# A change to a kernel

A Trainium2 kernel in raw Bass. Each change is traced through the code before it is run; then its result is given, and at the end why.

## The inputs

From the reference program:

~~~python
D_MODEL = 1024
BATCH = 1
SEQ = 128
DEPTH = 4
DEC_BATCH = 1
DEC_SEQ = 256
PAST_LEN = 128
GRID_W = 64
N_MIXERS = 4
N_LAYERS_POOL = (DEPTH + 3) // 4
N_LAYERS_SSD = (DEPTH + 2) // 4
N_LAYERS_CONV = (DEPTH + 1) // 4
N_LAYERS_ATTN = DEPTH // 4
N_MOD = 6
EPS = 1e-6
POOL_WINDOWS = (2, 4, 8, 16)
POOL_GROUP = D_MODEL // len(POOL_WINDOWS)
SSD_D_INNER = 2 * D_MODEL
SSD_HEAD_DIM = 64
SSD_HEADS = SSD_D_INNER // SSD_HEAD_DIM
SSD_GROUPS = 8
SSD_STATE = 128
SSD_CONV = 3
SSD_CHUNK = 128
SSD_GN = SSD_GROUPS * SSD_STATE
SSD_CONV_DIM = SSD_D_INNER + 2 * SSD_GN
SSD_IN_DIM = SSD_D_INNER + SSD_CONV_DIM + 2 * SSD_HEADS
CONF_KERNEL = 31
ATTN_HEADS = 8
ATTN_KV_HEADS = 2
ATTN_HEAD_DIM = 128
ROPE_THETA = 10000.0
Q_BLOCK = 128
FFN_DIM = 2816
FFN_CONV = 3
kernel_name = 'hybrid_diffusion_prefix_trunk_step'
~~~

The reference program's inputs, by name, type and shape:

~~~text
x_prompt: float32 [1, 128, 1024]
x_sample: float32 [1, 256, 1024]
state_ssd: float32 [1, 1, 2, 32, 64, 128]
cache_k: float32 [1, 1, 128, 2, 128]
cache_v: float32 [1, 1, 128, 2, 128]
c: float32 [1, 1024]
c_ctx: float32 [1024]
w_mod: float32 [4, 1024, 6144]
b_mod: float32 [4, 6144]
norm_g: float32 [4, 4, 1024]
pool_w: float32 [1, 4, 256, 256]
pool_scale: float32 [1, 1024]
ssd_w_in: float32 [1, 1024, 6208]
ssd_conv_w: float32 [1, 3, 4096]
ssd_conv_b: float32 [1, 4096]
ssd_dt_bias: float32 [1, 2, 32]
ssd_a_log: float32 [1, 2, 32]
ssd_d: float32 [1, 2, 32]
ssd_norm_g: float32 [1, 2048]
ssd_w_out: float32 [1, 2048, 1024]
conf_w_in: float32 [1, 1024, 2048]
conf_b_in: float32 [1, 2048]
conf_dw: float32 [1, 31, 1024]
conf_dw_b: float32 [1, 1024]
conf_ln_g: float32 [1, 1024]
conf_ln_b: float32 [1, 1024]
conf_w_out: float32 [1, 1024, 1024]
conf_b_out: float32 [1, 1024]
attn_w_qkv: float32 [1, 1024, 1536]
attn_q_g: float32 [1, 128]
attn_k_g: float32 [1, 128]
attn_w_o: float32 [1, 1024, 1024]
ffn_w_in: float32 [4, 1024, 5632]
ffn_dw: float32 [4, 3, 5632]
ffn_dw_b: float32 [4, 5632]
ffn_w_out: float32 [4, 2816, 1024]
~~~

## The kernel

This version passes the check below. Parts that the changes do not touch are left out, as marked.

~~~python
from contextlib import ExitStack
import numpy as np
import concourse.bass as bass
from concourse import mybir
F32 = mybir.dt.float32
F32R = mybir.dt.float32r
BF16 = mybir.dt.bfloat16
ALU = mybir.AluOpType
ACT = mybir.ActivationFunctionType
AX = mybir.AxisListType
P = 128
D = 1024
KD = D // P
CTX, LAT = 128, 256
LAT0 = CTX + 1
COLS = CTX + 1 + LAT + 1
AT = [0, LAT0, LAT0 + P]
# ... lines 18 to 28 left out
SSD_HEADS, HEAD = 32, 64
GROUPS, STATE = 8, 128
HPG = SSD_HEADS // GROUPS
GW = HPG * HEAD
# ... lines 33 to 40 stand in the diff
DT_LEAST = 1e-37
TAPS31 = 31
REACH = TAPS31 // 2
CGAP = REACH + CTX + REACH + 1 + LAT + REACH
CGAP_AT = [REACH, 2 * REACH + 1 + CTX]
CONVOLVED = CGAP - TAPS31 + 1
CONV_DVE = 3
CONV_PE = KD - CONV_DVE
QUARTER = 4
LANES = P // QUARTER
TAP_GROUPS = -(-TAPS31 // QUARTER)
SHIFTED = CONVOLVED + QUARTER * (TAP_GROUPS - 1)
# ... lines 53 to 58 stand in the diff
C_TAPS = CONV_DVE * TAPS31
C_BIN = C_TAPS + CONV_PE * QUARTER * TAP_GROUPS
C_DWB, C_LNG, C_LNB, C_ALL = (C_BIN + k * KD for k in (2, 3, 4, 5))
AH, AKV, AD = 8, 2, 128
REP = AH // AKV
PAST = 128
# ... lines 65 to 88 left out
def plan():
# ... lines 90 to 101 left out
    for s in order:
# ... lines 103 to 106 left out
        for _ in range(s.chunks):
            owner.append(s)
            dve += not s.name.startswith("conf")
            dve_at.append(dve)
    return {s.name: s for s in order}, order, owner, dve_at
def mod_plan():
    total = 6 * DEPTH
    phases = [list(range(START_VECTORS))]
    while phases[-1][-1] + 1 < total:
        first = phases[-1][-1] + 1
        phases.append(list(range(first, min(first + END_VECTORS, total))))
    slot, uses, before, last, count = [], [], [], {}, {}
    for n, vectors in enumerate(phases):
        for i in range(MOD_PIECES * len(vectors)):
            s = i % (MOD_SLOTS if n else START_SLOTS)
            count[s] = count.get(s, 0) + 1
            slot.append(s)
            uses.append(count[s])
            before.append(last.get(s))
            last[s] = len(slot) - 1
    return phases, slot, uses, before
def build_trunk(nc, a, out):
# ... lines 129 to 131 left out
    with ExitStack() as ctx:
        def sb(name, shape, dt=F32, stack=ctx):
            return stack.enter_context(nc.sbuf_tensor(name, shape, dt))
        def sem(name):
# ... lines 136 to 141 stand in the diff
        raw = sb("raw", [P, SLOTS, WIDE])
        w_hi = sb("w_hi", [P, SLOTS, WIDE], F32R)
        w_lo = sb("w_lo", [P, SLOTS, WIDE], F32R)
        mod_raw = sb("mod_raw", [P, 2, 2 * D])
        gb = sb("gb", [P, 2, D])
        rowc = sb("rowc", [P, D])
        with ExitStack() as part:
# ... lines 149 to 172 left out
        with ExitStack() as part:
# ... lines 174 to 177 left out
        with ExitStack() as part:
# ... lines 179 to 182 left out
        with ExitStack() as part:
            mod_base = sb("mod_base", [P, MOD_SLOTS - 2, 2 * D], F32, part)
        with ExitStack() as part:
            sb("g_under", [P, KF, 2, COLS], F32, part)
            mod_acc = sb("mod_acc", [P, 2 * D], F32, part)
        with ExitStack() as part:
            sb("mod_row0_under", [P, len(WINDOWS), POOL_W], F32, part)
            mod_row0 = sb("mod_row0", [P, 2, 2 * D], F32, part)
        with ExitStack() as part:
            mod_y = []
            for i, count in enumerate((2, 3, 2)):
                with ExitStack() as under:
# ... lines 195 to 197 left out
        with ExitStack() as part:
            zt = sb("zt", [P, KI, COLS], F32, part)
            xbc = sb("xbc", [P, CONV_TILES, COLS], F32, part)
            state0 = sb("state0", [P, 2, 2, GW], F32, part)
# ... lines 202 to 205 left out
        with ExitStack() as part:
# ... lines 207 to 209 left out
        with ExitStack() as part:
            conf_tab = sb("conf_tab", [P, C_ALL], F32, part)
# ... lines 212 to 215 left out
            tap_diag = sb("tap_diag", [P, CONV_PE, QUARTER, TAP_GROUPS, LANES], F32, part)
            glu = sb("glu", [P, KD, GLU_W], F32, part)
            convolved = sb("convolved", [P, KD, CONVOLVED], F32, part)
        with ExitStack() as part:
# ... lines 220 to 234 left out
        glu_dram = nc.dram_tensor("glu_dram", [CONV_PE, P, GLU_W], F32, kind="Internal").ap()
        rows_dram = nc.dram_tensor("rows_dram", [2 + 2 * DEPTH, 16 * P], F32, kind="Internal").ap()
        g_hi, g_lo = g[:, :, 0, :], g[:, :, 1, :]
        flat_mod = mod_raw[:, :, :].rearrange("p s n -> p (s n)")
        flat_gb = gb[:, :, :].rearrange("p s n -> p (s n)")
        flat_wk = wk[:, :, :].rearrange("p s n -> p (s n)")
        flat_stage = stage[:, :, :, :].rearrange("p s k n -> p (s k n)")
# ... lines 242 to 257 stand in the diff
        ln_sq = flat_wk[:, 0:4 * CONVOLVED].rearrange("p (s n) -> p s n", s=4)
        ln_std = flat_stage[:, 0:CONVOLVED]
        ln_inv = flat_stage[:, 512:512 + CONVOLVED]
        pair = [ctx.enter_context(nc.psum_tensor(f"pair{i}", [P, 1024], F32)) for i in range(4)]
        def bank(i):
            return pair[i // 2][:, i % 2 * 512:(i % 2 + 1) * 512]
# ... lines 264 to 326 left out
        s_copied = sem("s_copied")
        s_cum = sem("s_cum")
        s_cexp = sem("s_cexp")
        s_seg = sem("s_seg")
        s_sum = sem("s_sum")
        s_rows = sem("s_rows")
        s_exp = sem("s_exp")
        s_w = sem("s_w")
# ... lines 335 to 338 left out
        s_y = sem("s_y")
# ... lines 340 to 348 left out
        ssd_std_ready = sem("ssd_std_ready")
        ssd_inv_ready = sem("ssd_inv_ready")
        conf_loaded = sem("conf_loaded")
# ... lines 352 to 357 stand in the diff
        pe_conv = sem("pe_conv")
        ln_sum = sem("ln_sum")
        ln_centred = sem("ln_centred")
# ... lines 361 to 399 left out
            return s.width if s.name.startswith("conf") else s.width // 2
        def event(t, c):
# ... lines 402 to 407 stand in the diff
        def last_unit(e):
            return e < event(2 * DEPTH - 1, 0)
# ... lines 410 to 422 left out
        def seg_bank(u, d):
            return bank((2, 3, 7)[(2 * u + d) % 3])
        def latent_step(v):
            return 3 * (v // 2) + 1 + v % 2
# ... lines 427 to 461 left out
        def _(sp):
# ... lines 463 to 478 left out
            def load_gate(t):
# ... lines 480 to 482 left out
                sp.dma_start(gb[:, :, :].rearrange("p s n -> p (s n)"),
                             rows_dram[2 + t:3 + t, :].broadcast_to([P, 2 * D])).then_inc(gb_loaded, 16)
# ... lines 485 to 491 left out
            sp.dma_start(rowc[:, :], a["pool_scale"].broadcast_to([P, D])).then_inc(loaded0, 16)
# ... lines 493 to 498 left out
            for r in range(2):
                sp.wait_ge(row_stored[r], 16)
                sp.dma_start(row0[:, r, :, :].rearrange("p s n -> p (s n)"),
                             rows_dram[r:r + 1, :].broadcast_to([P, 2 * D])).then_inc(row0_loaded, 16)
# ... lines 503 to 518 left out
            def scan_traffic():
                for g in range(GROUPS):
                    if g >= 2:
                        sp.wait_ge(s_y, 3 * (g - 2) + 3)
# ... lines 523 to 528 left out
                    if g >= 1:
                        sp.wait_ge(s_taken, 3 * (g - 1) + 1)
                        sp.dma_start(out["state"][:, :, (g - 1) * GW:g * GW], state_new).then_inc(state_stored, 16)
                sp.wait_ge(s_taken, 3 * (GROUPS - 1) + 1)
                sp.dma_start(out["state"][:, :, (GROUPS - 1) * GW:], state_new).then_inc(state_stored, 16)
# ... lines 534 to 537 left out
            for n, s in enumerate(order[1:], 1):
# ... lines 539 to 576 left out
                elif s.name == "conf_in":
                    load_to(s.n0 + 10)
                    load_gate(4)
                    sp.dma_start(rowc[:, :], a["conf_out_b"].broadcast_to([P, D])).then_inc(rowc_loaded, 16)
                    load_ends(4, 0, 1)
                    for k in range(CONV_PE):
# ... lines 583 to 620 left out
        def _(pool):
# ... lines 622 to 630 left out
            def unit_low(t, c):
                e, cols = event(t, c), slice(AT[c], AT[c] + P)
# ... lines 633 to 655 left out
            def scan_pool():
                for g, c, u, v in steps():
                    pool.wait_ge(s_copied, u + 1)
                    xt = turned[u % SCAN_SLOTS][:, P:P + GW].rearrange("p (h q) -> p h q", h=HPG)
                    if u:
                        pool.wait_ge(s_state, u)
                    for d in state_dirs(c):
                        h0 = d * SSD_HEADS + g * HPG
                        ins = pool.tensor_tensor(x_end[:, d, :].rearrange("p (h q) -> p h q", h=HPG), xt,
                                                 to_end[:, c, h0:h0 + HPG].unsqueeze(2).broadcast_to([P, HPG, HEAD]),
                                                 ALU.mult)
                    ins.then_inc(s_xend, 1)
# ... lines 668 to 674 stand in the diff
            def ssd_end():
                n0 = lin["ssd_out"].n0
                for m in range(KI):
                    low_to(n0 + SLOTS + max(0, m - 6) // 2)
                    pool.wait_ge(y_sq_ready, m + 1)
                    if m == 1:
                        pool.wait_ge(state_stored, 16 * GROUPS)
                        pool.tensor_tensor(ssd_sum, ssd_sq[:, 0, :], ssd_sq[:, 1, :], ALU.add).then_inc(y_sq_added, 1)
                    elif m:
                        pool.wait_ge(y_sq_added, m - 1)
                        pool.tensor_tensor(ssd_sum, ssd_sum, ssd_sq[:, m % 4, :], ALU.add).then_inc(y_sq_added, 1)
                low_to(n0 + KI)
            def conf_pool():
# ... lines 688 to 691 left out
                for k, (_, w, _) in enumerate(STREAMS):
                    pool.memset(glu[:, :, end:CGAP_AT[k]], 0.0)
                    end = CGAP_AT[k] + w
                pool.memset(glu[:, :, end:], 0.0).then_inc(glu_ready, 1)
                for m in range(KD):
                    low_to(n0 + 2 * m + 5)
                    pool.wait_ge(evac, EVAC_CONF + 2 * m + 2)
                    for c0, w, k in STREAMS:
                        pool.tensor_tensor(glu[:, m, CGAP_AT[k]:CGAP_AT[k] + w], linear_half[:, m % HALF_SLOTS, c0:c0 + w],
                                           gate_half[:, m % HALF_SLOTS, c0:c0 + w], ALU.mult).then_inc(glu_ready, 1)
                    low_to(n0 + 2 * m + 6)
            def rope_pool():
                n0 = lin["qk"].n0
                pool.wait_ge(attn_loaded, 32)
                for i, t in enumerate(QK_ORDER):
                    low_to(n0 + i + 5)
                    pool.wait_ge(qk_normed, i + 1)
                    to = q_turned[:, t, :] if t < AH else k_all[:, t - AH, PAST:]
                    pool.tensor_tensor(to, qkv[:, t, LAT0:LAT0 + LAT], attn_tab[:, A_COS:A_COS + LAT],
# ... lines 711 to 732 left out
        def _(act):
            done = [0]
            def round_to(n):
                while done[0] < min(n, chunks):
# ... lines 737 to 741 left out
                    act.activation(w_hi[:, m % SLOTS, 0:w], raw[:, m % SLOTS, 0:w], ACT.Copy).then_inc(w_rounded, 1)
# ... lines 743 to 782 left out
            def unit_high(t, c):
                e, cols = event(t, c), slice(AT[c], AT[c] + P)
                act.wait_ge(stage_act, e + 1)
                act.wait_ge(stage_dve, e + 1)
                act.activation(h_hi[:, :, cols], stage[:, e % 2, :, :], ACT.Copy).then_inc(h_hi_ready, 1)
# ... lines 788 to 803 left out
            def copy_row(r):
# ... lines 805 to 807 left out
                act.activation(grow[:, r % 2, :], ROW_BANK[0:16, 0:P], ACT.Copy).then_inc(row_copied, 1)
# ... lines 809 to 811 left out
            def ffn_in(l):
                s = lin[f"ffn_in{l}"]
                p0 = l * PAIRS
                for j in range(FFN_TILES):
                    c, pr = s.conv0 + j, j // 2
                    if j % 2 == 0 and j:
                        act.wait_ge(gate_ready, p0 + pr)
                        act.activation(g_hi[:, pr - 1, :], gate[:, (pr - 1) % 2, :], ACT.Copy).then_inc(g_hi_ready, 1)
# ... lines 820 to 829 left out
                act.activation(g_hi[:, PAIRS - 1, :], gate[:, (PAIRS - 1) % 2, :], ACT.Copy).then_inc(g_hi_ready, 1)
# ... lines 831 to 849 left out
            def dt_prepare():
                act.activation(rowc[:, 960:1024], dt_rows[:, 1, :], ACT.Exp).then_inc(dt_act, 1)
                act.wait_ge(w_used, lin["ssd_dt"].n0 + 1)
                act.activation(dt_columns, bank(7)[0:NDT, 0:COLS], ACT.Copy).then_inc(evac, 1)
# ... lines 854 to 856 left out
                act.activation(rowc[:, 576:768], rowc[:, 384:576], ACT.Exp, scale=-1.0).then_inc(dt_act, 1)
                for m in range(1, KI):
# ... lines 859 to 862 left out
                    if m == 6:
                        act.wait_ge(z_dt, DT_DVE - 1)
                        act.activation(to_end, to_end, ACT.Exp).then_inc(dt_act, 1)
                        act.activation(full_decay, full_decay, ACT.Exp).then_inc(dt_act, 1)
                        act.wait_ge(dt_pe, 3)
                        act.activation(cum_rows[:, :, :], bank(4)[:, 0:3 * P].rearrange("p (c i) -> p c i", c=3),
                                       ACT.Copy).then_inc(dt_act, 1)
# ... lines 870 to 885 stand in the diff
                            ins = act.activation(to[:, hs], seg_bank(u, d)[:, hs], ACT.Exp, bias=shift[:, c, col:col + 1])
                        ins.then_inc(s_exp, 1)
# ... lines 888 to 901 left out
            def conf_mix():
                s = lin["conf_in"]
                act.wait_ge(conf_loaded, 16)
                def conv_evac(k):
                    m = CONV_DVE + k
                    act.wait_ge(pe_tap, k + 1)
                    act.activation(convolved[:, m, :], bank(4 + k % 2)[:, 0:CONVOLVED], ACT.Identity,
                                   bias=conf_tab[:, C_DWB + m:C_DWB + m + 1]).then_inc(pe_conv, 1)
# ... lines 910 to 915 stand in the diff
                        conv_evac(done_conv)
                        done_conv += 1
# ... lines 918 to 921 left out
                    act.activation((linear_half, gate_half)[gated][:, tile % HALF_SLOTS, :], tile_bank(m)[:, 0:COLS],
                                   ACT.Sigmoid if gated else ACT.Identity, bias=conf_tab[:, C_BIN + m:C_BIN + m + 1]
                                   ).then_inc(evac, 1)
                    if m == 3:
                        copy_row(6)
# ... lines 927 to 935 stand in the diff
                        act.wait_ge(ln_sq_sum, m - 3)
                    act.activation(ln_sq[:, m % 4, :], convolved[:, m, :], ACT.Square).then_inc(ln_sq_ready, 1)
                act.wait_ge(ln_sq_sum, KD)
                act.activation(ln_std, bank(7)[:, 0:CONVOLVED], ACT.Sqrt, scale=1.0 / D,
                               bias=eps_col[:, 0:1]).then_inc(ln_std_ready, 1)
                for m in range(KD + 1):
                    if m < KD:
                        act.wait_ge(ln_scaled, m + 1)
                        act.activation(convolved[:, m, :], convolved[:, m, :], ACT.Silu,
                                       scale=conf_tab[:, C_LNG + m:C_LNG + m + 1],
                                       bias=conf_tab[:, C_LNB + m:C_LNB + m + 1]).then_inc(mid_ready, 1)
                    if m:
                        act.wait_ge(mid_ready, m)
                        for c0, w, k in STREAMS:
                            ins = act.activation(h_hi[:, m - 1, c0:c0 + w],
                                                 convolved[:, m - 1, CONVOLVED_AT[k]:CONVOLVED_AT[k] + w], ACT.Copy)
                        ins.then_inc(mid_hi, 1)
            def qk_mix():
                s = lin["qk"]
                for i in range(QK + 1):
                    if i < QK:
                        t = QK_ORDER[i]
                        act.wait_ge(w_used, s.n0 + i + 1)
                        act.activation(qkv[:, t, :], tile_bank(i)[:, 0:COLS], ACT.Copy)
# ... lines 960 to 972 left out
                for c in range(3):
# ... lines 974 to 977 left out
                    act.activation(v_rows[:, c, :], bank(c)[:, 0:AKV * AD], ACT.Copy).then_inc(v_copied, 1)
                round_to(lin["attn_out"].n0 + SLOTS)
            def attn_act():
                for u in range(3 * AH + 3):
                    if u < 3 * AH:
# ... lines 983 to 987 left out
                        act.activation(prob[:, u % 2, 0:w], bank(u % 2)[:, 0:w], ACT.Exp, scale=SCALE,
                                       bias=neg_max[:, u % 2:u % 2 + 1], accum_out=row_sum[:, u % 2:u % 2 + 1]
                                       ).then_inc(att_exp, 1)
                    if 2 <= u < 3 * AH + 2:
# ... lines 992 to 996 left out
                        act.activation(prob_t[:, b % 2, 0:w], bank(2 + b % 2)[:, 0:w], ACT.Copy).then_inc(att_pt, 1)
                    if u >= 3:
# ... lines 999 to 1001 left out
                        act.activation(h_hi[:, h, AT[c]:AT[c] + P], bank(4 + b % 2)[:, 0:P], ACT.Copy).then_inc(att_hi, 1)
# ... lines 1003 to 1014 left out
            for k in range(KD):
                act.wait_ge(pooled, k + 1)
                act.activation(h_hi[:, k, :], bank(6 + k % 2)[:, 0:COLS], ACT.Copy).then_inc(pooled_hi, 1)
            transition(0, lin["ffn_in0"].n0)
            for l in range(DEPTH):
# ... lines 1020 to 1038 left out
                if l + 1 < DEPTH:
                    transition(2 * l + 1, lin[["ssd_conv", "conf_in", "qk"][l]].n0)
                    if l == 1:
                        act.wait_ge(mod_used, end_pieces(3)[-1] + 1)
                        act.dma_start(conf_tab[:, :], a["conf_tab"]).then_inc(conf_loaded, 16)
# ... lines 1044 to 1051 left out
        def _(vec):
# ... lines 1053 to 1065 left out
            def mod_vector(i):
# ... lines 1067 to 1073 left out
                vec.tensor_tensor(modc[:, l % 2, v, :, :], mod_turned[:, i % 2, :, 0:2].rearrange("p t s -> p s t"),
                                  b_mod[:, l, v, :].unsqueeze(1).broadcast_to([P, 2, KD]), ALU.add).then_inc(mod_done, 1)
            def coefficient(l, part):
# ... lines 1077 to 1079 left out
                if part % 2 == 0:
                    vec.scalar_tensor_tensor(out=coef[:, l % 2, part, :, :], in0=modc[:, l % 2, v, :, :], scalar=1.0,
                                             in1=gain, op0=ALU.add, op1=ALU.mult).then_inc(coef_ready, 1)
# ... lines 1083 to 1100 left out
            def weigh(t, c):
                e, s = event(t, c), STREAM[c]
                to = wk[:, e % 2, :]
# ... lines 1104 to 1108 left out
                if t in (0, 4):
                    if t == 4:
                        vec.wait_ge(rowc_loaded, 16)
                    vec.tensor_tensor(to, src, rowc[:, :], ALU.add if t else ALU.mult).then_inc(pre_ready, 1)
# ... lines 1113 to 1115 left out
                vec.tensor_tensor(to, src, gb[:, s, :], ALU.mult).then_inc(weighed, 1)
            def residual(t, c):
# ... lines 1118 to 1123 left out
                vec.scalar_tensor_tensor(out=x[:, c, :], in0=wk[:, e % 2, :], scalar=inv[:, i:i + 1], in1=x[:, c, :],
                                         op0=ALU.mult, op1=ALU.add).then_inc(x_ready, 1)
# ... lines 1126 to 1168 left out
            def ffn_in(l):
                s = lin[f"ffn_in{l}"]
                p0 = l * PAIRS
                for j in range(FFN_TILES):
# ... lines 1173 to 1175 left out
                    vec.scalar_tensor_tensor(out=acc[:, j % 4, 1:COLS], in0=b[:, 0:COLS - 1], scalar=taps[:, l, j, 0:1],
                                             in1=acc[:, j % 4, 1:COLS], op0=ALU.mult, op1=ALU.add).then_inc(tap_first, 1)
# ... lines 1178 to 1182 left out
                    vec.scalar_tensor_tensor(out=acc[:, j % 4, 0:COLS - 1], in0=b[:, 1:COLS], scalar=taps[:, l, j, 2:3],
                                             in1=acc[:, j % 4, 0:COLS - 1], op0=ALU.mult, op1=ALU.add).then_inc(conv_done, 1)
# ... lines 1185 to 1193 left out
            def ssd_conv():
                s = lin["ssd_conv"]
                for j in range(CONV_TILES):
# ... lines 1197 to 1199 left out
                    vec.scalar_tensor_tensor(out=xbc[:, j, 1:COLS], in0=b[:, 0:COLS - 1], scalar=ssd_taps[:, j, 0:1],
                                             in1=xbc[:, j, 1:COLS], op0=ALU.mult, op1=ALU.add).then_inc(tap_first, 1)
                    vec.wait_ge(tap_first, c + 1)
                    vec.scalar_tensor_tensor(out=xbc[:, j, 0:COLS - 1], in0=b[:, 1:COLS], scalar=ssd_taps[:, j, 2:3],
                                             in1=xbc[:, j, 0:COLS - 1], op0=ALU.mult, op1=ALU.add).then_inc(conv_done, 1)
                    low_to(s.n0 + j + 5)
                low_to(lin["ssd_z"].n0 + 4)
            def dt_prepare():
# ... lines 1208 to 1212 left out
                r, v, mag, e, q = (rowc[:, j * 192:(j + 1) * 192] for j in range(5))
                v3 = v.rearrange("p (c h) -> p c h", c=3)
                vec.wait_ge(dt_pe, 1)
                link(vec.tensor_tensor(v3, bank(6)[:, 0:192].rearrange("p (c h) -> p c h", c=3),
                                       dt_rows[:, 0, :].unsqueeze(1).broadcast_to([P, 3, NDT]), ALU.add))
# ... lines 1218 to 1220 left out
                link(vec.tensor_scalar(r, e, 2.0, None, ALU.add))
# ... lines 1222 to 1225 left out
                for k in (13, 11, 9, 7, 5, 3):
                    link(vec.scalar_tensor_tensor(out=q, in0=q, scalar=1.0 / k, in1=mag, op0=ALU.add, op1=ALU.mult))
                link(vec.scalar_tensor_tensor(out=q, in0=q, scalar=1.0, in1=r, op0=ALU.add, op1=ALU.mult))
                link(vec.tensor_scalar(v, v, 0.0, None, ALU.max))
                flat_dt = dtv[:, :, :].rearrange("p c h -> p (c h)")
                link(vec.scalar_tensor_tensor(out=flat_dt, in0=q, scalar=2.0, in1=v, op0=ALU.mult, op1=ALU.add))
                link(vec.scalar_tensor_tensor(out=adt, in0=rowc[:, 960:1024].unsqueeze(1).broadcast_to([P, 3, NDT]),
# ... lines 1233 to 1236 left out
                ch.did(vec.tensor_tensor(head_row[:, :].rearrange("p (d h) -> p d h", d=2), halves[:, :, 0, :],
                                         halves[:, :, 1, :], ALU.add))
# ... lines 1239 to 1246 left out
                ch.did(vec.scalar_tensor_tensor(out=shift[:, :, :], in0=cum, scalar=-1.0,
                                                in1=log_dt.rearrange("p (c h) -> p c h", c=3), op0=ALU.mult, op1=ALU.add))
# ... lines 1249 to 1259 left out
            def scan_dve():
                skip = ssd_cols[:, 0, :]
                ch.did(vec.tensor_tensor(skip, skip, ssd_cols[:, 1, :], ALU.add))
                ch.wait()
                def output(g, c, u):
                    vec.wait_ge(s_y, u + 1)
                    c0 = AT[c]
                    for t in range(2):
                        k = 2 * g + t
                        ins = vec.scalar_tensor_tensor(
                            out=xbc[:, k, c0:c0 + P], in0=xbc[:, k, c0:c0 + P], scalar=skip[:, k:k + 1],
                            in1=bank(4 + u % 2)[:, t * P:(t + 1) * P], op0=ALU.mult, op1=ALU.add)
# ... lines 1272 to 1275 left out
                def take_state(g, c, u):
# ... lines 1277 to 1280 left out
                        vec.tensor_copy(state_new, bank(6).rearrange("p (d n) -> p d n", d=2)).then_inc(s_taken, 1)
                        return
                    d = c - 1
# ... lines 1284 to 1312 stand in the diff
                take_state(*ALL_STEPS[-1][:3])
                for step in ALL_STEPS[-SCAN_LAG:]:
                    output(*step[:3])
            def ssd_end():
                n0 = lin["ssd_out"].n0
                vec.wait_ge(s_out, 3 * GROUPS)
                vec.wait_ge(s_y, 3 * GROUPS)
# ... lines 1320 to 1333 left out
            def conf_mix():
                vec.wait_ge(conf_loaded, 16)
                ch.did(vec.tensor_tensor(ident4[:, :], ident[:, 0:LANES], ident[:, LANES:2 * LANES], ALU.add))
                for q in range(2, QUARTER):
                    ch.wait()
                    ch.did(vec.tensor_tensor(ident4[:, :], ident4[:, :], ident[:, q * LANES:(q + 1) * LANES], ALU.add))
                ch.wait()
                for k in range(CONV_PE):
                    at = C_TAPS + k * QUARTER * TAP_GROUPS
                    width = QUARTER * TAP_GROUPS
                    vec.tensor_tensor(tap_diag[:, k, :, :, :].rearrange("p q t c -> p (q t) c"),
                                      ident4[:, :].unsqueeze(1).broadcast_to([P, width, LANES]),
                                      conf_tab[:, at:at + width].unsqueeze(2).broadcast_to([P, width, LANES]),
                                      ALU.mult).then_inc(diag_ready, 1)
                low_to(lin["conf_in"].n0 + 2 * KD + SLOTS)
                for group in CONV_GROUPS:
                    size = len(group)
# ... lines 1351 to 1365 stand in the diff
                                             in1=convolved[:, m, :], op0=ALU.mult, op1=ALU.add).then_inc(ln_centred, 1)
                vec.wait_ge(ln_std_ready, 1)
                vec.reciprocal(ln_inv, ln_std).then_inc(ln_inv_ready, 1)
# ... lines 1369 to 1371 left out
                for m in range(KD + 2):
                    if m < KD:
                        vec.tensor_tensor(convolved[:, m, :], convolved[:, m, :], ln_inv, ALU.mult).then_inc(ln_scaled, 1)
                    if m >= 2:
                        t = m - 2
                        vec.wait_ge(mid_hi, t + 1)
                        for c0, w, k in STREAMS:
                            ins = vec.tensor_tensor(h_lo[:, t, c0:c0 + w],
                                                    convolved[:, t, CONVOLVED_AT[k]:CONVOLVED_AT[k] + w],
# ... lines 1381 to 1383 left out
            def qk_mix():
                n0 = lin["qk"].n0
                vec.wait_ge(attn_loaded, 32)
                def rotate(i):
# ... lines 1388 to 1393 left out
                    to = q_turned[:, t, :] if t < AH else k_all[:, t - AH, PAST:]
                    vec.wait_ge(qk_cos, i + 1)
                    vec.wait_ge(qk_sin, i + 1)
                    vec.tensor_tensor(to, to, rot_sin[:, i % 2, :], ALU.add).then_inc(qk_turned, 1)
# ... lines 1398 to 1411 left out
            def attn_dve():
                def o_low(b):
                    h, c = b // 3, b % 3
                    vec.wait_ge(att_hi, b + 1)
                    cols = slice(AT[c], AT[c] + P)
# ... lines 1417 to 1458 left out
            for c in range(3):
# ... lines 1460 to 1462 left out
                vec.tensor_tensor(h_rows[:, c, :], h_rows[:, c, :], row0[:, 1, STREAM[c], :], ALU.add).then_inc(rows_ready, 1)
# ... lines 1464 to 1497 left out
        def _(ten):
# ... lines 1499 to 1501 left out
            def mod_piece(p):
# ... lines 1503 to 1507 left out
                to = mod_bank(i)
# ... lines 1509 to 1558 left out
            def out_part(hi, lo, k, n, c, first, last):
                cols = slice(AT[c], AT[c] + P)
                for half in range(2):
                    to = bank(2 * c + half)
# ... lines 1563 to 1565 left out
                    ins = ten.matmul(to, hi[:, k, cols], wl, start=False, stop=last)
# ... lines 1567 to 1620 left out
            def dt_prepare():
# ... lines 1622 to 1626 left out
                for c in range(3):
                    ins = ten.transpose(bank(6)[:, c * NDT:(c + 1) * NDT], dt_columns[:, AT[c]:AT[c] + P],
# ... lines 1629 to 1633 left out
                for d in range(2):
                    hs = slice(d * SSD_HEADS, (d + 1) * SSD_HEADS)
                    ten.matmul(cum[:, :, hs], tri[:, d, :], adt[:, :, hs], start=True, stop=True, skip_group_check=True)
                ten.matmul(bank(5)[:, 192:384], ones[:, :], adt.rearrange("p c h -> p (c h)"),
                           start=True, stop=True, skip_group_check=True).then_inc(dt_pe, 1)
                for c in range(3):
                    for d in range(2):
                        hs = slice(d * SSD_HEADS, (d + 1) * SSD_HEADS)
                        for rows in range(2 * d, 2 * d + 2):
                            ins = ten.matmul(bank(4)[rows * SSD_HEADS:(rows + 1) * SSD_HEADS, c * P:(c + 1) * P],
                                             adt[:, c, hs], tri[:, d, :], start=True, stop=True, skip_group_check=True)
# ... lines 1645 to 1647 left out
            def scan_pe():
                def output(g, c, u, v, heads):
                    if heads[0] == 0:
                        if u >= 2:
                            ten.wait_ge(s_out, u - 1)
                        ten.wait_ge(s_w, u + 1)
                        ten.wait_ge(s_copied, u + 1)
# ... lines 1655 to 1659 left out
                    for h in heads:
                        o = b[HEAD * (h % 2):HEAD * (h % 2 + 1), h // 2 * P:(h // 2 + 1) * P]
                        hs, ws = slice(h * HEAD, (h + 1) * HEAD), slice(h * P, (h + 1) * P)
# ... lines 1663 to 1670 stand in the diff
                        ins.then_inc(s_y, 1)
                def outside_of(u, d):
                    ten.matmul(seg_bank(u, d), ident_r[:, :], outside[:, d, :].unsqueeze(1).broadcast_to([P, HPG, P]),
                               start=False, stop=True, skip_group_check=True).then_inc(s_seg, 1)
                def states(c, u):
                    ten.wait_ge(s_copied, u + 1)
# ... lines 1677 to 1679 left out
                    for d in state_dirs(c):
                        ins = ten.matmul(bank(6)[:, d * GW:(d + 1) * GW], turned[u % SCAN_SLOTS][:, 0:P], x_end[:, d, :],
                                         start=True, stop=True, skip_group_check=True)
                    ins.then_inc(s_state, 1)
                ten.wait_ge(xbc_ready, CONV_TILES)
                ten.wait_ge(s_rows, 2)
                for g, c, u, v in steps():
# ... lines 1687 to 1692 stand in the diff
                    for t in range(2):
                        ten.transpose(b[:, (t + 1) * P:(t + 2) * P], xbc[:, 2 * g + t, cols], ident[:, :])
                    ten.matmul(b[:, 3 * P:], xbc[:, KI + g, cols], xbc[:, KI + GROUPS + g, cols],
                               start=True, stop=True).then_inc(s_turned, 1)
                    if u:
                        states((u - 1) % 3, u - 1)
# ... lines 1699 to 1705 stand in the diff
                                             cum_rows[:, c, :], start=h == 0, stop=False, skip_group_check=True)
                        ins.then_inc(s_cum, 1)
                        if not c:
                            outside_of(u, d)
                    for d in range(2):
                        if u >= SCAN_LAG:
                            output(*ALL_STEPS[u - SCAN_LAG], range(2 * d, 2 * d + 2))
                        if c:
                            ten.wait_ge(s_cexp, 2 * v + d + 1)
                            outside_of(u, d)
                states(2, 3 * GROUPS - 1)
                for step in ALL_STEPS[-SCAN_LAG:]:
                    output(*step, range(HPG))
            def ssd():
# ... lines 1720 to 1728 left out
                def ready(k):
                    ten.wait_ge(y_lo_ready, k + 1)
                    if k == KI - TAIL:
                        ten.wait_ge(y_sq_added, KI - 1)
                        for c in range(3):
                            ins = ten.matmul(bank(6)[:, c:c + 1], ssd_sum[:, AT[c]:AT[c] + P], ones[:, 0:1], start=True,
                                             stop=True, skip_group_check=True)
                        ins.then_inc(y_sum, 1)
                def free(c):
                    ten.wait_ge(s_out, 3 * GROUPS)
                    ten.wait_ge(s_taken, 3 * GROUPS)
                    ten.wait_ge(s_w, 3 * GROUPS)
                out_product(sums, 2, y_hi, y_lo, ready, free)
            def conf():
                s = lin["conf_in"]
                in_start(3)
                def conv(k):
# ... lines 1746 to 1750 left out
                    for t in range(TAP_GROUPS):
                        for q in range(QUARTER):
                            ins = ten.matmul(b[q * LANES:(q + 1) * LANES, 0:CONVOLVED], tap_diag[:, k, q, t, :],
                                             shifted[:, k % SHIFT_SLOTS, q, QUARTER * t:QUARTER * t + CONVOLVED],
                                             start=t == 0, stop=t == TAP_GROUPS - 1, skip_group_check=True)
                    ins.then_inc(pe_tap, 1)
                def mean_part(m, first, last):
# ... lines 1758 to 1764 stand in the diff
                    if j >= 4:
                        ten.wait_ge(evac, EVAC_CONF + j - 3)
                    in_tile(s, j, 3)
                    if conv_behind(j) is not None:
                        conv(conv_behind(j))
# ... lines 1770 to 1775 stand in the diff
                    ins = mean_part(m, False, m == CONV_DVE - 1)
                ins.then_inc(ln_sum, 1)
                for m in range(KD):
                    ten.wait_ge(ln_sq_ready, m + 1)
                    ten.matmul(bank(7)[:, 0:CONVOLVED], ones[:, :], ln_sq[:, m % 4, :], start=m == 0, stop=m == KD - 1
# ... lines 1781 to 1783 left out
                def free(c):
                    ten.wait_ge(pe_conv, CONV_PE)
                    ten.wait_ge(evac, EVAC_CONF + 2 * KD)
                out_product(lin["conf_out"], 4, h_hi, h_lo, ready, free)
            def attn():
# ... lines 1789 to 1817 left out
                for c in range(3):
                    cols = slice(AT[c], AT[c] + P)
# ... lines 1820 to 1877 left out
            def pool_mix():
# ... lines 1879 to 1904 left out
                for c in range(3):
# ... lines 1906 to 1910 left out
                    for g in range(4):
                        to = pair[c][:, g * 256:(g + 1) * 256]
# ... lines 1913 to 2034 left out
~~~

## The check

Each version is built for the chip and then run in the instruction-level simulator with its race detector on. The run must end, and the outputs must be finite and agree with the reference within bounds. A version can fail by a data race, a semaphore race, a deadlock, NaN or inf, wrong values, a read of memory that it has not written, or a refusal by the build. The simulator fills memory that was never written with NaN and refuses most reads of bytes that still belong to an earlier tile.

## Change 1, to the kernel above

~~~diff
--- before.py
+++ after.py
@@ -33,8 +33,9 @@
 KI = INNER // P
 CONV_TILES = KI + 2 * GROUPS
 NDT = 2 * SSD_HEADS
-SCAN_LAG = 2
+SCAN_LAG = 3
 SCAN_SLOTS = SCAN_LAG + 1
+C_SLOTS = 3
 DT_ADT = 18
 DT_DVE = DT_ADT + 3
 FAR = 2.0 ** 100
@@ -53,6 +54,7 @@
 GLU_W = SHIFTED + QUARTER
 SHIFT_SLOTS = 3
 CONV_BEHIND = 7
+TAPS_OUT_BEHIND = 13
 CONV_GROUPS = [(0, 1), (2,)]
 HALF_SLOTS = 3
 CONVOLVED_AT = [at - REACH for at in CGAP_AT]
@@ -136,6 +138,8 @@
             return ctx.enter_context(nc.semaphore(name))
         x = sb("x", [P, 3, D])
         h_hi = sb("h_hi", [P, KD, COLS], F32R)
+        with ExitStack() as part:
+            under_h_lo = sb("under_h_lo", [P, KD, COLS], F32, part)
         h_lo = sb("h_lo", [P, KD, COLS], F32R)
         wk = sb("wk", [P, 2, D])
         stage = sb("stage", [P, 2, KD, P])
@@ -242,16 +246,16 @@
         def by_dir(ap):
             return ap.rearrange("p (d n) -> p d n", d=2)
         decay = [flat_mod[:, k * 512:(k + 1) * 512] for k in range(SCAN_SLOTS)]
-        decay_back = [flat_mod[:, 1536 + k * 512:2048 + k * 512] for k in range(2)]
-        c_scaled = [by_dir(flat_mod[:, 3072:4096]), by_dir(flat_gb[:, 1024:2048])]
-        turned = [flat_gb[:, 0:512], flat_gb[:, 512:1024], flat_wk[:, 0:512]]
+        one_way = [[flat_mod[:, 2048 + d * 1024 + k * 512:2560 + d * 1024 + k * 512] for d in range(2)] for k in range(2)]
+        c_scaled = [by_dir(flat_gb[:, 1024:2048]), by_dir(flat_wk[:, 512:1536]), by_dir(rowc[:, :])]
+        turned = [flat_gb[:, 0:512], flat_gb[:, 512:1024], flat_wk[:, 0:512], flat_stage[:, 1408:1920]]
         adt = flat_wk[:, 512:704].rearrange("p (c h) -> p c h", c=3)
         log_dt = flat_wk[:, 704:896]
         x_end = by_dir(flat_wk[:, 1536:2048])
         state_new = by_dir(flat_stage[:, 0:512])
         to_end = flat_stage[:, 512:704].rearrange("p (c h) -> p c h", c=3)
         full_decay = flat_stage[:, 704:896].rearrange("p (c h) -> p c h", c=3)
-        state1 = by_dir(flat_stage[:, 896:1408])
+        state1 = [[under_h_lo[:, 2 * k + d, AT[1]:AT[1] + GW] for d in range(2)] for k in range(2)]
         dt_columns = flat_stage[0:NDT, 1408:1408 + COLS]
         ssd_sq = flat_wk[:, 0:4 * COLS].rearrange("p (s n) -> p s n", s=4)
         ssd_sum = flat_stage[:, 0:COLS]
@@ -352,6 +356,7 @@
         glu_ready = sem("glu_ready")
         conf_tap = sem("conf_tap")
         shift_loaded = [sem(f"shift_loaded{i}") for i in range(SHIFT_SLOTS)]
+        tap_copied = sem("tap_copied")
         glu_stored = [sem(f"glu_stored{i}") for i in range(SHIFT_SLOTS)]
         diag_ready = sem("diag_ready")
         pe_tap = sem("pe_tap")
@@ -402,6 +407,8 @@
             return 3 * t + c
         def squares(t, c, which):
             return 3 + (2 * event(t, c) + which if t < 2 * DEPTH - 1 else 2 * event(t, 0) + c)
+        def tap_bank(m):
+            return bank((7, 6)[m % 2])[:, 0:CONVOLVED]
         def conv_behind(j):
             k = (j - CONV_BEHIND) // 2 - CONV_DVE
             return k if j % 2 and 0 <= k < CONV_PE else None
@@ -668,7 +675,7 @@
                     if c:
                         for d in range(2):
                             pool.wait_ge(s_cexp, 2 * v + d + 1)
-                            cs = c_scaled[v % 2][:, d, :].rearrange("p (h i) -> p h i", h=HPG)
+                            cs = c_scaled[v % C_SLOTS][:, d, :].rearrange("p (h i) -> p h i", h=HPG)
                             c0 = AT[c]
                             pool.tensor_tensor(cs, cs, xbc[:, KI + GROUPS + g, c0:c0 + P].unsqueeze(1).broadcast_to(
                                 [P, HPG, P]), ALU.mult).then_inc(s_cs, 1)
@@ -870,16 +877,16 @@
             def scan_act():
                 for g, c, u, v in steps():
                     if c:
-                        if v >= 2:
-                            act.wait_ge(s_y, latent_step(v - 2) + 1)
+                        if v >= C_SLOTS:
+                            act.wait_ge(s_y, latent_step(v - C_SLOTS) + 1)
                         for d in range(2):
                             act.wait_ge(s_cum, 2 * u + d + 1)
-                            act.activation(c_scaled[v % 2][:, d, :], seg_bank(u, d), ACT.Exp).then_inc(s_cexp, 1)
+                            act.activation(c_scaled[v % C_SLOTS][:, d, :], seg_bank(u, d), ACT.Exp).then_inc(s_cexp, 1)
                     for d in range(2):
                         act.wait_ge(s_seg, 2 * u + d + 1)
-                        if d and u >= 2:
+                        if u >= 2:
                             act.wait_ge(s_sum, u - 1)
-                        to = decay_back[u % 2] if d else seg_bank(u, 0)
+                        to = one_way[u % 2][d]
                         for h in range(HPG):
                             hs = slice(h * P, (h + 1) * P)
                             col = d * SSD_HEADS + g * HPG + h
@@ -910,6 +917,9 @@
                 def glu_store(k):
                     act.wait_ge(glu_ready, 1 + 2 * (CONV_DVE + k) + 2)
                     act.dma_start(glu_dram[k], glu[:, CONV_DVE + k, :]).then_inc(glu_stored[k % SHIFT_SLOTS], 16)
+                def taps_out(m):
+                    act.wait_ge(conf_tap, TAPS31 * max(g[-1] + 1 for g in CONV_GROUPS if m in g))
+                    act.activation(convolved[:, m, :], tap_bank(m), ACT.Copy).then_inc(tap_copied, 1)
                 done_conv = 0
                 for m in range(2 * KD):
                     if m and conv_behind(m - 1) is not None:
@@ -927,9 +937,14 @@
                     round_to(s.n0 + m + 5)
                     if gated and tile > CONV_DVE:
                         glu_store(tile - CONV_DVE - 1)
+                    if m == TAPS_OUT_BEHIND:
+                        taps_out(0)
+                        taps_out(1)
                 glu_store(CONV_PE - 1)
-                for k in range(done_conv, CONV_PE):
+                for k in range(done_conv, CONV_PE - 1):
                     conv_evac(k)
+                taps_out(2)
+                conv_evac(CONV_PE - 1)
                 for m in range(KD):
                     act.wait_ge(ln_centred, m + 1)
                     if m >= 4:
@@ -1284,29 +1299,28 @@
                     h0 = d * SSD_HEADS + g * HPG
                     if c == 1:
                         vec.wait_ge(state_loaded[g % 2], 16 * (g // 2 + 1))
-                    if g:
-                        vec.wait_ge(s_y, 3 * g)
+                    if g >= 2:
+                        vec.wait_ge(s_y, 3 * (g - 1))
                     n = ch.did(vec.tensor_tensor(
-                        state1[:, d, :].rearrange("p (h q) -> p h q", h=HPG),
+                        state1[g % 2][d].rearrange("p (h q) -> p h q", h=HPG),
                         state0[:, g % 2, d, :].rearrange("p (h q) -> p h q", h=HPG),
                         full_decay[:, c, h0:h0 + HPG].unsqueeze(2).broadcast_to([P, HPG, HEAD]), ALU.mult))
                     ch.wait(n)
-                    vec.tensor_tensor(state1[:, d, :], state1[:, d, :], bank(6)[:, d * GW:(d + 1) * GW],
+                    vec.tensor_tensor(state1[g % 2][d], state1[g % 2][d], bank(6)[:, d * GW:(d + 1) * GW],
                                       ALU.add).then_inc(s_taken, 1)
                 for g, c, u, v in steps():
                     vec.wait_ge(s_turned, u + 1)
                     if u >= SCAN_SLOTS:
                         vec.wait_ge(s_y, u - SCAN_SLOTS + 1)
-                    vec.tensor_copy(turned[u % SCAN_SLOTS], bank(u % 2)).then_inc(s_copied, 1)
+                    vec.tensor_copy(turned[u % SCAN_SLOTS][:, 0:P + GW], bank(u % 2)[:, 0:P + GW]).then_inc(s_copied, 1)
                     if u:
                         take_state(*ALL_STEPS[u - 1][:3])
                     vec.wait_ge(s_exp, 2 * u + 2)
-                    vec.tensor_tensor(seg_bank(u, 0), seg_bank(u, 0), decay_back[u % 2], ALU.add).then_inc(s_sum, 1)
+                    to = decay[u % SCAN_SLOTS]
+                    vec.tensor_tensor(to, one_way[u % 2][0], one_way[u % 2][1], ALU.add).then_inc(s_sum, 1)
                     vec.wait_ge(s_sum, u + 1)
-                    vec.wait_ge(s_copied, u + 1)
-                    vec.tensor_tensor(decay[u % SCAN_SLOTS].rearrange("p (h i) -> p h i", h=HPG),
-                                      seg_bank(u, 0).rearrange("p (h i) -> p h i", h=HPG),
-                                      turned[u % SCAN_SLOTS][:, P + GW:].unsqueeze(1).broadcast_to([P, HPG, P]),
+                    w = to.rearrange("p (h i) -> p h i", h=HPG)
+                    vec.tensor_tensor(w, w, bank(u % 2)[:, P + GW:].unsqueeze(1).broadcast_to([P, HPG, P]),
                                       ALU.mult).then_inc(s_w, 1)
                     if u >= SCAN_LAG:
                         output(*ALL_STEPS[u - SCAN_LAG][:3])
@@ -1351,15 +1365,17 @@
                     base = group[0] * TAPS31
                     for m in group:
                         vec.wait_ge(glu_ready, 1 + 2 * m + 2)
-                        vec.tensor_scalar(convolved[:, m, :], glu[:, m, 0:CONVOLVED], conf_tab[:, m * TAPS31:m * TAPS31 + 1],
+                        if m >= 2:
+                            vec.wait_ge(tap_copied, m - 1)
+                        vec.tensor_scalar(tap_bank(m), glu[:, m, 0:CONVOLVED], conf_tab[:, m * TAPS31:m * TAPS31 + 1],
                                           conf_tab[:, C_DWB + m:C_DWB + m + 1], ALU.mult, ALU.add).then_inc(conf_tap, 1)
                     for k in range(1, TAPS31):
                         for m in group:
                             vec.wait_ge(conf_tap, base + size * (k - 1) + m - group[0] + 1)
                             vec.scalar_tensor_tensor(
-                                out=convolved[:, m, :], in0=glu[:, m, k:k + CONVOLVED],
+                                out=tap_bank(m), in0=glu[:, m, k:k + CONVOLVED],
                                 scalar=conf_tab[:, m * TAPS31 + k:m * TAPS31 + k + 1],
-                                in1=convolved[:, m, :], op0=ALU.mult, op1=ALU.add).then_inc(conf_tap, 1)
+                                in1=tap_bank(m), op0=ALU.mult, op1=ALU.add).then_inc(conf_tap, 1)
                 vec.wait_ge(ln_sum, 1)
                 for m in range(KD):
                     vec.scalar_tensor_tensor(out=convolved[:, m, :], in0=bank(6)[:, 0:CONVOLVED], scalar=-1.0 / D,
@@ -1663,8 +1679,8 @@
                         terms = [(turned[u % SCAN_SLOTS][:, P + h * HEAD:P + (h + 1) * HEAD], decay[u % SCAN_SLOTS][:, ws])]
                         if c:
                             for d in range(2):
-                                st = state0[:, g % 2, d, hs] if d == c - 1 else state1[:, d, hs]
-                                terms.append((st, c_scaled[v % 2][:, d, ws]))
+                                st = state0[:, g % 2, d, hs] if d == c - 1 else state1[g % 2][d][:, hs]
+                                terms.append((st, c_scaled[v % C_SLOTS][:, d, ws]))
                         for n, (lhs, rhs) in enumerate(terms):
                             ins = ten.matmul(o, lhs, rhs, start=n == 0, stop=n == len(terms) - 1)
                     if heads[-1] == HPG - 1:
@@ -1687,6 +1703,7 @@
                     c0 = AT[c]
                     if u >= 2:
                         ten.wait_ge(s_copied, u - 1)
+                        ten.wait_ge(s_w, u - 1)
                     b = bank(u % 2)
                     cols = slice(c0, c0 + P)
                     ten.transpose(b[:, 0:P], xbc[:, KI + g, cols], ident[:, :])
@@ -1699,7 +1716,7 @@
                     for d in range(2):
                         i = 2 * u + d - 3
                         if i >= 0:
-                            ten.wait_ge(s_exp if i % 2 else s_w, i + 1 if i % 2 else i // 2 + 1)
+                            ten.wait_ge(s_exp, i + 1)
                         for h in range(HPG):
                             col = d * SSD_HEADS + g * HPG + h
                             ins = ten.matmul(seg_bank(u, d)[:, h * P:(h + 1) * P], head_row[:, col:col + 1].broadcast_to([P, P]),
@@ -1758,7 +1775,7 @@
                     if m >= CONV_DVE:
                         ten.wait_ge(pe_conv, m - CONV_DVE + 1)
                     else:
-                        ten.wait_ge(conf_tap, TAPS31 * max(g[-1] + 1 for g in CONV_GROUPS if m in g))
+                        ten.wait_ge(tap_copied, m + 1)
                     return ten.matmul(bank(6)[:, 0:CONVOLVED], ones[:, :], convolved[:, m, :], start=first, stop=last)
                 convolved_tiles = 0
                 for j in range(2 * KD):
@@ -1770,6 +1787,7 @@
                         convolved_tiles += 1
                 for k in range(convolved_tiles, CONV_PE):
                     conv(k)
+                ten.wait_ge(tap_copied, 2)
                 for m in range(CONV_DVE, KD):
                     mean_part(m, m == CONV_DVE, False)
                 for m in range(CONV_DVE):
~~~

### Trace

1. Hunks in order.
   - Constants: SCAN_LAG 3, hence SCAN_SLOTS 4; C_SLOTS 3; TAPS_OUT_BEHIND 13.
   - `under_h_lo` takes the bytes that `h_lo` then takes.
   - `decay`, `one_way`, `c_scaled`, `turned` and `state1` are placed anew.
   - Semaphore `tap_copied`; `tap_bank` on banks 7, 6.
   - Pool: C_SLOTS index.
   - Act: both directions' Exp go to `one_way`, wait on `s_sum`; `taps_out` added.
   - Vector: `state1` in two slots, shorter `turned` copy, sum in SBUF, product reads bank(u%2), taps in PSUM.
   - Tensor: `state1` slots, a wait on `s_w`, `s_exp` waits for seg banks, `tap_copied` waits.

2. Layout in flat_mod, 4096 columns. decay takes 0:512, 512:1024, 1024:1536, 1536:2048. one_way[0] takes 2048:2560 and 3072:3584; one_way[1] takes 2560:3072 and 3584:4096. These are disjoint and fill it exactly. In flat_wk, turned[2] is 0:512, c_scaled[1] 512:1536, x_end 1536:2048. In flat_gb, turned[0:2] is 0:1024 and c_scaled[0] 1024:2048. c_scaled[2] is all 1024 columns of rowc. turned[3] is stage 1408:1920 of 2048. No two live scan buffers overlap.

3. Does c_scaled[1] destroy adt (wk 512:704) or log_dt (704:896)? Its first write is v=1, u=2, after `s_cum` 5. The PE reads adt in dt_prepare, before scan_pe in its own order, and matmuls complete in program order. log_dt feeds `shift`, which Act's Exp at u=0 already uses as bias. rowc is first rewritten at v=2, u=4, later than both. dt_columns (stage 1408:1794) is read by transposes in dt_prepare; turned[3] is first written at u=3 after `s_turned` 4. The rowc reload sits in SP's conf_in branch, after load_to(n0+10), which needs the ssd_out and ffn chunks consumed. These uses close.

4. `state1` now lies in h_lo rows 0..3, columns 129:385 of 386. The separator columns 128 and 385 stay untouched. Could the PE still need h_lo? take_state follows `s_state`, incremented by the PE after every input projection in its queue; z is projected before scan_pe. The next h_lo fill is a transition after ssd_out. The state operands are F32 tensors, as is c_scaled, so the F32R type of h_lo is not involved. Each byte is written by the first tensor_tensor under `state1` before the add reads it, with `ch.wait(n)` between.

5. State slots. g=2 writes state1[0] after `s_y` 3, meaning outputs 0..2 (g=0) are complete. g=7 waits for 18, which covers steps 15..17 of g=5. Slot 0 therefore has no reader left. state0 is refilled by SP after `s_y` 3*(g-2)+3; for g=2 that is 3, reached at PE trip 5, while take_state for step 7 is at vector trip 8. Lag 3 leaves that satisfiable.

6. c_scaled ring. v=3 is u=5 and waits for `s_y` latent_step(0)+1=2, output 1, issued on the PE at trip 4. v=4 is u=7 and waits for 3, output 2, at trip 5. v=15 is u=23 and waits for latent_step(12)+1=20, output 19, at trip 22. Each index in Act, Pool and PE uses v % C_SLOTS. There is no cycle and no early overwrite.

7. Seg banks. Index i=2u+d reuses the bank of i-3. The PE waits for `s_exp` i-2: for u=2, d=0 it waits for 2, so Exp index 1 is complete. Act's cexp reads precede its Exp on one FIFO. The vector engine no longer touches seg banks, so the dropped `s_w` wait protected an access that has gone.

8. one_way. Act at u=2 waits for `s_sum` 1, vector's read of slot 0 at u=0. At u=23 it waits for 22, step 21. Vector waits for `s_exp` 2u+2 before reading both directions. decay[u%4] is written by the sum after `s_y` u-3: at u=4 that is 1, output 0, the slot's last reader. The removed `s_copied` wait protected the read of turned's last 128 columns; that read now comes from PSUM after `s_turned`. The copy still covers 0:384, and the printed readers use 0:128 and 128:384. In-place `w` waits for `s_sum` u+1, closing the same-engine read-after-write that the Trainium skill's VectorE page says DRAIN does not protect.

9. bank(u%2) is read late. Can the PE overwrite it? At trip u the PE waits for `s_copied` u-1 and `s_w` u-1; at u=2 both are 1, so product 0 is done. Does that deadlock? Product 0 needs `s_exp` 2, which the PE feeds within trip 0. Product 21 needs vector trip 21: `s_y` 18 (output 17, PE trip 20), states of 20 (PE trip 21), `s_exp` 44. All of these precede PE trip 23. The vector output of step 18 needs output 18 from PE trip 21. The chain ends; drains of the last three steps follow on both sides.

10. turned[u%4] also serves Pool and states. `s_y` u-3 means output u-4 finished, queued after states(u-4), which consumed Pool's x_end. Closed.

11. Conf taps. Width is 430-30=400 fp32, 1600 bytes, inside one bank. tensor_scalar writes fp32 PSUM; scalar_tensor_tensor has one SBUF tensor and one PSUM tensor input, which the Trainium skill's PSUM page permits. Successive taps wait for conf_tap. m=0 and m=2 share bank 7; m=2 waits for `tap_copied` 1, and m=1 has bank 6.

12. Act stops at m=13 for conf_tap 62. Those 62 need glu tiles 0 and 1, glu_ready 5, from evac of tile 3. Vector's low_to before the taps concerns conf chunks, which do not count in dve. No cycle arises. taps_out(2) waits for 93 after conv_evac(3); vector's last group needs only `tap_copied` 1 and glu 2. conv(4) needs bank 4, freed by an earlier evacuation.

13. Bank 6 becomes the mean bank. The PE waits for `tap_copied` 2 before mean_part(3), so m=1 has been copied; mean_part(2) waits for 3. Bank 7 becomes the square sum after ln_sq_ready 1, which Act issues after taps_out(2). Vector reads convolved after `ln_sum`, itself behind all copies.

14. Does another engine use banks 6 or 7 during conf_in? Vector writes bank 7 from glu_ready 3, while Act runs copy_row(6) at m=3 from ROW_BANK. ROW_BANK's definition is left out, so its bank cannot be settled here. Tile banks recycle at distance four and conv uses 4 and 5, which fits the printed lines. Earlier users of 6 and 7 finish before tile 1 can be evacuated.

15. Weighing: no printed line yields a race, cycle or wrong operand. The riskiest new access is the product's late read of bank(u%2), closed by `ten.wait_ge(s_w, u - 1)`. The remaining exposure is the unseen row bank. The forecast is a pass.

Verdict before the run: it passes the check (chance of passing: 80 in 100).

### Result

The version passed the check. It also gave the right result on a Trainium2 chip.

## Why change 1 passed

A near version read memory that it had not written, or went out of bounds:

~~~text
RuntimeError: Attempt to read data for sbuf tensor h_lo (id: 9) accessed memory that's potentially conflicting with
  - state1 (line 136, 
~~~

From that version to this one:

~~~diff
--- before.py
+++ after.py
@@ -140,5 +140,5 @@
         h_hi = sb("h_hi", [P, KD, COLS], F32R)
         with ExitStack() as part:
-            state1 = sb("state1", [P, 2, 2, GW], F32, part)
+            under_h_lo = sb("under_h_lo", [P, KD, COLS], F32, part)
         h_lo = sb("h_lo", [P, KD, COLS], F32R)
         wk = sb("wk", [P, 2, D])
@@ -256,4 +256,5 @@
         to_end = flat_stage[:, 512:704].rearrange("p (c h) -> p c h", c=3)
         full_decay = flat_stage[:, 704:896].rearrange("p (c h) -> p c h", c=3)
+        state1 = [[under_h_lo[:, 2 * k + d, AT[1]:AT[1] + GW] for d in range(2)] for k in range(2)]
         dt_columns = flat_stage[0:NDT, 1408:1408 + COLS]
         ssd_sq = flat_wk[:, 0:4 * COLS].rearrange("p (s n) -> p s n", s=4)
@@ -1302,9 +1303,9 @@
                         vec.wait_ge(s_y, 3 * (g - 1))
                     n = ch.did(vec.tensor_tensor(
-                        state1[:, g % 2, d, :].rearrange("p (h q) -> p h q", h=HPG),
+                        state1[g % 2][d].rearrange("p (h q) -> p h q", h=HPG),
                         state0[:, g % 2, d, :].rearrange("p (h q) -> p h q", h=HPG),
                         full_decay[:, c, h0:h0 + HPG].unsqueeze(2).broadcast_to([P, HPG, HEAD]), ALU.mult))
                     ch.wait(n)
-                    vec.tensor_tensor(state1[:, g % 2, d, :], state1[:, g % 2, d, :], bank(6)[:, d * GW:(d + 1) * GW],
+                    vec.tensor_tensor(state1[g % 2][d], state1[g % 2][d], bank(6)[:, d * GW:(d + 1) * GW],
                                       ALU.add).then_inc(s_taken, 1)
                 for g, c, u, v in steps():
@@ -1679,5 +1680,5 @@
                         if c:
                             for d in range(2):
-                                st = state0[:, g % 2, d, hs] if d == c - 1 else state1[:, g % 2, d, hs]
+                                st = state0[:, g % 2, d, hs] if d == c - 1 else state1[g % 2][d][:, hs]
                                 terms.append((st, c_scaled[v % C_SLOTS][:, d, ws]))
                         for n, (lhs, rhs) in enumerate(terms):
~~~

The easiest place to break was `state1`, which lies on bytes that `h_lo` uses before and after the scan. Each `h_lo` row has 386 columns, and a transition rewrites only `slice(AT[c], AT[c] + P)`: 0:128, 129:257 and 257:385. Columns 128 and 385 separate the streams and are not refilled there.

The line that keeps this right is `under_h_lo[:, 2 * k + d, AT[1]:AT[1] + GW]`. It takes columns 129:385 of rows 0 to 3, all of which the next transition writes again under `h_lo`.

The near version's `[P, 2, 2, GW]` is one run of 1024 columns. It covers flat columns 128, 385, 514, 771 and 900, five separators. Nothing printed rewrites them after the scan. The message names a read of `h_lo` that may conflict with `state1`; likely it is the first full-width moving read after the scan. The message is cut off, so the reading instruction is not shown.

The deciding rule, that the simulator refuses most reads of bytes still belonging to another tensor, comes from the check and the message. On a chip the near version would likely put state values where separators belong; not run.

The trace in hindsight. Step 5 ends on slot 0 right after its example g=7, which uses slot 1; the same wait covers both slots. Step 4 decided the case: it found that `state1` lies in columns 129:385 and that "The separator columns 128 and 385 stay untouched". It did not say that a transition refills only the other columns, which is what makes that fact decisive, and step 15 ranked the late read of bank(u%2) as the riskiest instead. Step 4's order of the z projection and step 14's users of banks 6 and 7 rested on left-out lines; "Earlier users of 6 and 7 finish before tile 1 can be evacuated" was a guess. The pass in the check and on the chip shows no failure from `ROW_BANK` in this version.

To carry over. When a scratch buffer is laid over a tensor that is live again later, compare its bytes with those the next fill rewrites, and check that gap or separator columns written once stay outside it.
